# A change to a kernel

A Trainium2 kernel in Tile. Each change is traced through the code before it is run; then its result is given, and at the end why.

## The inputs

From the reference program:

~~~python
D_MODEL = 2048
BATCH = 1
SEQ = 128
DEPTH = 1
DEC_BATCH = 1
DEC_SEQ = 512
PAST_LEN = 256
GRID_W = 64
S5_WIDTH = D_MODEL // 2
S5_GROUP = 16
S5_GROUPS = S5_WIDTH // S5_GROUP
S5_STATE = 64
DT_MIN = 0.001
DT_MAX = 0.1
SC_WIDTH = D_MODEL // 4
SC_K = 3
CF_WIDTH = D_MODEL // 4
CF_K = 31
N_BRANCH = 3
SPLITS = (S5_WIDTH, S5_WIDTH + SC_WIDTH, S5_WIDTH + 2 * SC_WIDTH, S5_WIDTH + 3 * SC_WIDTH,
          S5_WIDTH + 3 * SC_WIDTH + 2 * CF_WIDTH)
IN_COLS = SPLITS[-1] + N_BRANCH * D_MODEL
N_KEYS = 128
N_EXPERTS = N_KEYS * N_KEYS
PEER_HEADS = 8
PEER_TOPK = 16
PEER_QDIM = 256
PEER_CHUNK = 128
ALPHA = (2 * DEPTH) ** 0.25
BETA = (8 * DEPTH) ** -0.25
LN_EPS = 1e-6
kernel_name = "hybrid_s5_conv_peer_diffusion_step"
_first_inputs = setup_inputs
_narrow_inputs = setup_inputs
~~~

The reference program's inputs, by name, type and shape:

~~~text
x_prompt: float32 [1, 128, 2048]
x_sample: float32 [1, 512, 2048]
state_ssm: float32 [1, 1, 2, 64, 64, 2]
c: float32 [1, 2048]
c_ctx: float32 [2048]
w_mod: float32 [1, 2048, 12288]
b_mod: float32 [1, 12288]
w_in: float32 [1, 2048, 9728]
s5_lam_re: float32 [1, 2, 64, 64]
s5_lam_im: float32 [1, 2, 64, 64]
s5_log_dt: float32 [1, 2, 64]
s5_b_re: float32 [1, 2, 64, 64, 16]
s5_b_im: float32 [1, 2, 64, 64, 16]
s5_c_re: float32 [1, 2, 64, 16, 64]
s5_c_im: float32 [1, 2, 64, 16, 64]
s5_d: float32 [1, 1024]
s5_w_glu: float32 [1, 1024, 1024]
sc_conv_w: float32 [1, 3, 512]
sc_conv_b: float32 [1, 512]
cf_conv_w: float32 [1, 31, 512]
cf_conv_b: float32 [1, 512]
cf_ln_g: float32 [1, 512]
cf_ln_b: float32 [1, 512]
w_pa: float32 [1, 1024, 2048]
w_pb: float32 [1, 512, 2048]
w_pc: float32 [1, 512, 2048]
w_o: float32 [1, 2048, 2048]
ln1_g: float32 [1, 2048]
ln1_b: float32 [1, 2048]
peer_w_q: float32 [1, 2048, 2048]
peer_k1: float32 [1, 128, 128]
peer_k2: float32 [1, 128, 128]
peer_u: float32 [1, 16384, 2048]
peer_v: float32 [1, 16384, 2048]
ln2_g: float32 [1, 2048]
ln2_b: float32 [1, 2048]
~~~

## The kernel

This version passes the check below. Parts that the changes do not touch are left out, as marked.

~~~python
# ... lines 1 to 3 stand in the diff
import concourse.tile as tile
from concourse import mybir
F32 = mybir.dt.float32
F32R = mybir.dt.float32r
I32 = mybir.dt.int32
U32 = mybir.dt.uint32
AF = mybir.ActivationFunctionType
ALU = mybir.AluOpType
AX = mybir.AxisListType
PSUM = bass.MemoryType.PSUM
DRAM = bass.MemoryType.DRAM
D = 2048
KT = 16
NT = 640
NP = 128
NL = 512
ALPHA = 2.0 ** 0.25
EPS = 1e-6
# ... lines 22 to 27 stand in the diff
    r = np.arange(128)
    c[:, C_ID:C_ID + 128] = np.eye(128)
    c[:, C_IOTA:C_IOTA + 128] = r[None]
# ... lines 31 to 36 stand in the diff
    t = np.arange(NL)
    r = (t // 64).astype(f)
    col = (t % 64).astype(f)
    nf = D // 4
    freq = (f(1.0) / np.power(f(10000.0), np.arange(nf, dtype=f) / f(nf))).astype(f)
    ar = r[:, None] * freq
    ac = col[:, None] * freq
    return np.concatenate([np.sin(ar), np.cos(ar), np.sin(ac), np.cos(ac)], -1).astype(f)
def pos_parts(p):
    tab = np.zeros((128, 1024), np.float32)
    tab[:8] = p[::64, :1024]
    tab[64:] = p[:64, 1024:]
    t = np.arange(NL)
    oh = np.zeros((128, NL), np.float32)
    oh[t // 64, t] = 1.0
    oh[64 + t % 64, t] = 1.0
    return tab, oh
def layout(i):
    A = lambda x: np.ascontiguousarray(x)
# ... lines 56 to 61 stand in the diff
    cc = np.stack([n["c_ctx"], n["c"][0]], -1)
    o["cT"] = A(cc.reshape(KT, 128, 2).transpose(1, 0, 2))
    wm = n["w_mod"][0].reshape(8, 2, 128, 24, 512)
    o["wmod"] = A(wm.transpose(3, 0, 2, 1, 4))
    o["bmod"] = A(np.broadcast_to(n["b_mod"][0], (2, 6 * D)))
    def colmajor(w, kt):
        k, c = w.shape
        w = w.reshape(k // (128 * kt), kt, 128, c // 128, 128)
        return A(w.transpose(3, 0, 2, 1, 4))
    o["win"] = colmajor(n["w_in"][0], 8)
    o["wglu"] = colmajor(n["s5_w_glu"][0], 8)
    o["wpa"] = colmajor(n["w_pa"][0], 8)
    o["wpbc"] = colmajor(np.concatenate([n["w_pb"][0], n["w_pc"][0]], 0), 8)
    o["wq"] = colmajor(n["peer_w_q"][0], 8)
    o["wo"] = A(n["w_o"][0].reshape(8, 2, 128, 4, 512).transpose(3, 0, 2, 1, 4))
    st = lambda x: x.transpose(0, 2, 1).reshape(128, 64)
    h0 = n["state_ssm"][0, 0]
    o["s5p"] = A(np.stack([
        st(n["s5_lam_re"][0]), st(n["s5_lam_im"][0]),
        st(np.broadcast_to(n["s5_log_dt"][0][:, :, None], (2, 64, 64))),
        st(h0[..., 0]), st(h0[..., 1])], 1))
    sb = lambda x: x.transpose(0, 2, 1, 3).reshape(128, 64, 16)
    o["s5b"] = A(np.stack([sb(n["s5_b_re"][0]), sb(n["s5_b_im"][0])], 1))
    sc = lambda x: x.transpose(0, 3, 1, 2).reshape(128, 64, 16)
    o["s5c"] = A(np.stack([sc(n["s5_c_re"][0]), sc(n["s5_c_im"][0])], 1))
    o["s5d"] = A(np.tile(n["s5_d"][0].reshape(64, 16).T, (8, 1)))
    o["scw"] = A(np.concatenate([n["sc_conv_w"][0], n["sc_conv_b"]], 0).reshape(4, 4, 128).transpose(2, 1, 0))
    cf = np.concatenate([n["cf_conv_w"][0], n["cf_conv_b"], n["cf_ln_g"], n["cf_ln_b"]], 0)
    o["cfw"] = A(cf.reshape(34, 4, 128).transpose(2, 1, 0))
    o["lnr"] = A(np.concatenate([n["ln1_g"], n["ln1_b"], n["ln2_g"], n["ln2_b"]], 0))
# ... lines 92 to 100 stand in the diff
    def __getitem__(self, i):
        p, kt, c = i
        return list.__getitem__(self, kt // 4)[p, kt % 4, c]
class Kern:
    def __init__(self, nc, tc, I, O):
        self.nc, self.tc, self.I, self.O = nc, tc, I, O
        self.raw_bufs, self.hl_bufs, self.fill = 2, 3, None
    def dump(self, name, ap):
        if name in self.O:
            self.nc.sync.dma_start(self.O[name], ap)
    def pool(self, name, side="left", space=None):
        kw = dict(space=space) if space is not None else dict(side=side, reuse_waits="tile")
        if space is PSUM:
            kw["reuse_waits"] = "tile"
        return self.tc.alloc_tile_pool(name=name, bufs=1, **kw)
    def close(self, *pools):
        for p in pools:
            p.release()
            if VERBOSE:
                p.print_usage()
    def setup(self):
        nc = self.nc
        self.dr = self.pool("dr", space=DRAM)
        self.cp = self.pool("const")
        self.wp = self.pool("stream")
        self.c = self.cp.tile([128, C_N], F32, name="cst")
        nc.sync.dma_start(self.c, self.I["cst"])
        self.ident = self.c[:, C_ID:C_ID + 128]
        self.iota = self.c[:, C_IOTA:C_IOTA + 128]
    def piece(self, src, shape, eng=None, rp=None, hl=None):
        nc = self.nc
        if not rp:
            raw = self.wp.tile([128] + shape, F32, name="wr", tag="wr", bufs=self.raw_bufs)
        else:
            raw = rp[0].tile([128] + shape, F32, name="wrx", tag="wrx", bufs=rp[1])
        nc.sync.dma_start(raw, src)
        h, l = hl or (self.wp.tile([128] + shape, F32R, name=n, tag=n, bufs=self.hl_bufs) for n in ("wh", "wl"))
        nc.scalar.copy(h, raw)
        (eng or nc.vector).tensor_sub(l, raw, h.bitcast(F32))
        return h, l
    def split(self, h, l, src):
        self.nc.scalar.copy(h, src)
        self.nc.vector.tensor_sub(l, src, h.bitcast(F32))
    def mod_init(self, lp, zp):
        nc = self.nc
        self.modc = self.cp.tile([128, 6, KT, 2], F32, name="modc")
        self.modr = self.dr.tile([2, 6, D], F32, name="modr")
# ... lines 148 to 158 left out
    def mod_chunk(self, n, ps, rp=None, tag="m", tb=4):
        nc = self.nc
        v, q = divmod(n, 4)
        acc = ps.tile([128, 512], F32, name="b", tag=tag, bufs=tb)
        for kp in range(8):
            if rp and kp in (1, 2, 4, 5, 6):
                raw = rp[0].tile([128, 2, 512], F32, name="wrx", tag="wrx", bufs=rp[1])
# ... lines 166 to 188 left out
        one = 1.0 if v in (1, 4) else 0.0
# ... lines 190 to 211 left out
    def ln_stats(self, pool, x):
        nc = self.nc
        st = pool.tile([128, 4, 6], F32, name="bst", tag="bst", bufs=2)
        for j in range(4):
            nc.vector.bn_stats(st[:, j, :], x[:, j * 512:(j + 1) * 512])
        mv = pool.tile([128, 2], F32, name="bmv", tag="bmv", bufs=2)
        nc.vector.bn_aggr(mv, st)
        return mv[:, 0:1], self.rstd(pool, mv[:, 1:2], [128, 1], "rs")
# ... lines 220 to 227 left out
            p = pool.tile([128, 512], F32, name="xp", tag="xp", bufs=1)
            nc.sync.dma_start(p, self.I["pos"][(b - 1) * 128:b * 128, s])
            nc.gpsimd.tensor_add(x[:, s], x[:, s], p)
    def modulate_T(self, pool, ps, xn, seq, v, h, l, t0, tag, tb):
        nc = self.nc
        for k4 in range(4):
            pt = ps.tile([128, 4, 128], F32, name="tp", tag=tag, bufs=tb)
            for k in range(4):
                kt = k4 * 4 + k
                nc.tensor.transpose(pt[:, k, :], xn[:, kt * 128:(kt + 1) * 128], self.ident)
            m = pool.tile([128, 4, 128], F32, name="mm", tag="t4", bufs=2)
            for k in range(4):
                kt = k4 * 4 + k
                sc, sh = (self.modc[:, i, kt, seq:seq + 1] for i in (v + 1, v))
                if k < 2:
                    nc.scalar.activation(m[:, k, :], pt[:, k, :], AF.Identity, scale=sc, bias=sh)
                else:
                    nc.vector.tensor_scalar(m[:, k, :], pt[:, k, :], sc, sh, op0=ALU.mult, op1=ALU.add)
            s = slice(k4 * 4, k4 * 4 + 4)
            self.split(h[:, s, t0:t0 + 128], l[:, s, t0:t0 + 128], m)
    def start(self):
# ... lines 249 to 254 left out
        raw = [slot(q, "xn", F32) for q in range(4)]
        self.xh, self.xl = Quarters(), Quarters()
# ... lines 257 to 261 left out
        ps = self.ps = self.pool("ps1", space=PSUM)
        tab = lp.tile([128, 1024], F32, name="ptab")
        oh = lp.tile([128, NL], F32, name="poh")
# ... lines 265 to 289 left out
        def quarter(q):
            T = []
# ... lines 292 to 307 left out
        X = [load(b) for b in range(3)]
# ... lines 309 to 313 left out
        def part(q):
            quarter(q)
            self.early.products(q)
        do = dict(b=block, t=turn, p=params, q=part)
        steps = dict(STEPS)
# ... lines 319 to 330 left out
        for _ in last:
# ... lines 332 to 354 left out
    def cmul(self, P, out, a, b, shape, tag, eng=None):
# ... lines 356 to 373 left out
        lr, li = prm[:, 0], prm[:, 1]
# ... lines 375 to 459 left out
        B = P.tile([128, 2, 4, 16], F32, name="tB", bufs=2)
        nc.sync.dma_start(B, self.I["s5b"][:, :, g0:g0 + 4, :])
        C = P.tile([128, 2, 4, 16], F32, name="tC", bufs=2)
# ... lines 463 to 468 left out
        sh = [128, 4, 8, 16]
# ... lines 470 to 488 left out
        kb = ps.tile([128, 4, 128], F32, name="m", tag="m", bufs=4)
# ... lines 490 to 514 left out
        acc = [ps.tile([128, 320], F32, name="a", tag="a", bufs=4) for _ in range(2)]
        hl = [self.piece(self.I["win"][ct, kh], [8, 128], None, kh and self.more) for kh in range(2)]
        self.mm_T(acc, hl, self.xh, self.xl, [(0, 320), (320, 320)], 8, self.fill)
        return acc
    def mm_T(self, acc, hl, xh, xl, cols, kpp, fill=None):
        nc = self.nc
        nk = len(hl) * kpp
        for kt in range(nk):
            h, l = hl[kt // kpp]
            h, l = h[:, kt % kpp, :], l[:, kt % kpp, :]
            for w, x, i in ((h, xh, 0), (h, xl, 1), (l, xh, 2)):
                for a, (c0, n) in zip(acc, cols):
                    nc.tensor.matmul(a, w, x[:, kt, c0:c0 + n], start=kt == 0 and i == 0, stop=kt == nk - 1 and i == 2)
            if fill and kt % 4 == 3:
                next(fill, None)
    def evac(self, out, acc, fn=AF.Copy):
        for j, a in enumerate(acc):
            self.nc.scalar.activation(out[:, j * 320:(j + 1) * 320], a, fn)
    def padded(self, P, pad, name, bufs=1):
# ... lines 534 to 579 left out
        ones = self.c[:, C_ONES:C_ONES + 128]
# ... lines 581 to 634 left out
    def s5_scan(self, P):
        nc = self.nc
        T, F = self.T, self.FIN
# ... lines 638 to 640 left out
        def step(e, q, src, dst, n, nm):
            A = self.A8[q]
            sh = [128, 2, 2, 64]
# ... lines 644 to 664 left out
        st = P.tile([128, 2, 64], F32, name="st")
        self.cmul(P, (st[:, 0], st[:, 1]), (self.A3[:, 0], self.A3[:, 1]), (F[:, 0], F[:, 1]), [128, 64], "cf", nc.gpsimd)
        nc.gpsimd.dma_start(self.O["state"], st)
    def s5_out(self, P, ps, j):
# ... lines 669 to 674 left out
        for h in range(2):
            C = P.tile([128, 2, 4, 128], F32, name="C", tag="bt", bufs=2)
            nc.sync.dma_start(C, self.Cx_d[2 * j + h])
            p = ps.tile([NSLOT, 4, 128], F32, name="m", tag="m", bufs=4)
            for g in range(4):
                G = j * 8 + h * 4 + g
# ... lines 681 to 702 left out
    def project(self):
        nc = self.nc
        ps = self.ps
        self.U_d = self.dr.tile([8, 128, 8, NSLOT], F32, name="U_d")
        self.ya_d = self.dr.tile([8, 128, NT], F32, name="ya_d")
        P = self.pool("prep", side="right")
        self.more = (P, 2)
# ... lines 710 to 713 left out
        P = self.pool("s5", side="right")
        self.more = (P, 1)
        self.T = P.tile([128, NSLOT, 2, 64], F32, name="T")
# ... lines 717 to 728 left out
        self.more = (cv, 2)
        self.conv_branches(cv, ps)
        self.more = None
        self.close(cv)
        self.glp = self.pool("glu", side="right")
        G = self.glp
# ... lines 735 to 739 left out
        for _ in self.fill:
# ... lines 741 to 747 left out
    def merge(self):
        nc = self.nc
        ps = self.pool("ps2", space=PSUM)
        P = self.pool("branch")
# ... lines 752 to 766 left out
        self.hp = self.pool("h2T", side="right")
        self.hh = self.hp.tile([128, KT, NT], F32R, name="hh")
        self.hl = self.hp.tile([128, KT, NT], F32R, name="hl")
        G = self.pool("gated", side="right")
        for dt in range(KT):
            pa = self.piece(self.I["wpa"][dt, 0], [8, 128])
            pb = self.piece(self.I["wpbc"][dt, 0], [8, 128])
            m = G.tile([128, NT], F32, name="mg", tag="mg", bufs=2)
            for i, (p, s, k0) in enumerate(((pa, slice(0, 8), 0), (pb, slice(0, 4), 8), (pb, slice(4, 8), 12))):
                acc = [ps.tile([128, 320], F32, name="a", tag="a", bufs=8) for _ in range(2)]
                n = s.stop - s.start
                self.mm_T(acc, [(p[0][:, s], p[1][:, s])], yh[:, k0:k0 + n], yl[:, k0:k0 + n], cols, n)
                for a, (c0, w) in zip(acc, cols):
                    c = slice(c0, c0 + w)
                    g = G.tile([128, w], F32, name="gt", tag="gt", bufs=5)
                    nc.sync.dma_start(g, self.g_d[i * 16 + dt][:, c])
                    if i == 0:
                        nc.vector.tensor_mul(m[:, c], a, g)
                    else:
                        nc.vector.tensor_mul(g, a, g)
# ... lines 787 to 793 stand in the diff
        self.nc.sync.dma_start(t, src.to_broadcast([128, 512]))
        return t
    def wo(self, blocks, X, M, ps, eng=None):
        nc = self.nc
# ... lines 798 to 804 stand in the diff
                        self.x_rows(M, b, X[b])
                for n in range(2):
                    wh, wl = self.piece(self.I["wo"][n2 * 2 + n, kp], [2, 512], eng,
                                        (self.xp, 2) if n and kp else None)
                    for b in blocks:
                        for k in range(2):
                            for q, (m, w) in enumerate(((self.hh, wh), (self.hh, wl), (self.hl, wh))):
                                nc.tensor.matmul(acc[n, b], m[:, 2 * kp + k, b * 128:b * 128 + 128], w[:, k, :],
                                                 start=kp + k + q == 0,
                                                 stop=kp == 7 and k == 1 and q == 2)
            for n in range(2):
                s = slice((n2 * 2 + n) * 512, (n2 * 2 + n) * 512 + 512)
                for b in blocks:
                    g = self.rows(M, self.modr[min(b, 1), 2:3, s], "r1")
                    t = M.tile([128, 512], F32, name="gy", tag="gy", bufs=1)
                    nc.vector.tensor_mul(t, acc[n, b], g)
                    nc.vector.scalar_tensor_tensor(X[b][:, s], X[b][:, s], ALPHA, t, op0=ALU.mult, op1=ALU.add)
    def norms(self, blocks, X, T, ps):
        nc = self.nc
        for b in blocks:
            x = X[b]
# ... lines 826 to 840 stand in the diff
        c0 = min(blocks) * 128
# ... lines 842 to 848 stand in the diff
            for b in blocks:
# ... lines 850 to 856 stand in the diff
            q = self.xp.tile([128, 384], F32, name="q", tag="q", bufs=2)
            nc.scalar.copy(q[:, :w], acc[:, :w])
            if last:
# ... lines 860 to 865 stand in the diff
        for n in range(4):
            s = slice(n * 512, n * 512 + 512)
            for j, (a, o0, o1) in enumerate(((m, ALU.subtract, ALU.mult), (q, ALU.mult, ALU.add))):
                g = rows[j][:, s] if rows else self.rows(T, self.I["lnr"][r + j:r + j + 1, s], tag)
                self.nc.vector.scalar_tensor_tensor(x[:, s], x[:, s], a, g, op0=o0, op1=o1)
    def top16(self, vals, idx, src):
        v = self.nc.vector
        v.max(vals[:, 0:8], src)
        v.max_index(idx[:, 0:8], vals[:, 0:8], src)
# ... lines 875 to 887 stand in the diff
        v2 = V.rearrange("p (h two) k -> p h two k", two=2)
# ... lines 889 to 898 stand in the diff
        v.tensor_scalar(au[:, 0], SE, 4, None, op0=ALU.logical_shift_right)
        v.tensor_scalar(au[:, 1], SE, 15, None, op0=ALU.bitwise_and)
        v.tensor_copy(ab, au)
        for j in range(2):
# ... lines 903 to 909 stand in the diff
        nc.scalar.activation(g, g, AF.Exp)
        sm = T.tile([128, 8], F32, name="sm", tag="sm", bufs=1)
# ... lines 912 to 1134 stand in the diff
        self.l1 = [M.tile([128, D], F32, name="l1%d" % j) for j in range(2)]
        for j, t in enumerate(self.l1):
            nc.sync.dma_start(t, self.I["lnr"][j:j + 1].to_broadcast([128, D]))
        self.wo(A, X, M, ps)
        self.norms(A, X, M, ps)
# ... lines 1140 to 1179 stand in the diff
        self.P = kern.pool("early")
        self.acc = [[ps.tile([128, 320], F32, name="a", tag="a", bufs=4) for _ in range(2)] for _ in range(2)]
    def products(self, q):
        k, nc = self.k, self.k.nc
        if q % 2 == 0:
            self.w = [k.piece(k.I["win"][28 + ct, q // 2], [8, 128],
                              hl=[self.P.tile([128, 8, 128], F32R, name=n, tag=n, bufs=2) for n in ("eh", "el")])
                      for ct in range(2)]
        for ct in range(2):
            h, l = self.w[ct]
            for kt in range(q * 4, q * 4 + 4):
                for i, (w, x) in enumerate(((h, k.xh), (h, k.xl), (l, k.xh))):
                    for j, a in enumerate(self.acc[ct]):
                        nc.tensor.matmul(a, w[:, kt % 8, :], x[:, kt, j * 320:j * 320 + 320],
                                         start=kt + i == 0, stop=kt == 15 and i == 2)
        if q == 3:
            for ct in range(2):
                k.gate(ct, self.acc[ct])
            k.ngates = 2
# ... lines 1199 to 1205 left out
def kernel(**inputs):
# ... lines 1207 to 1210 left out
    I = {k[3:]: nc.dram_tensor(k, a.shape, mybir.dt.from_np(a.dtype), kind="ExternalInput").ap()
         for k, a in arrays.items()}
    O = {k: nc.dram_tensor("out_" + k, s, F32, kind="ExternalOutput").ap()
# ... lines 1214 to 1217 left out
    y, st = r["out_y"], r["out_state"]
    return (y[None, :NP], y[None, NP:],
            np.ascontiguousarray(st.reshape(2, 64, 2, 64).transpose(0, 3, 1, 2))[None, None])
~~~

## The check

Each version is built for the chip and then run in the instruction-level simulator with its race detector on. The run must end, and the outputs must be finite and agree with the reference within bounds. A version can fail by a data race, a semaphore race, a deadlock, NaN or inf, wrong values, a read of memory that it has not written, or a refusal by the build. The simulator fills memory that was never written with NaN and refuses most reads of bytes that still belong to an earlier tile. Tile gives a tile its slot at its first write; tiles of one tag take their slots in the order in which the code first writes them, while other ready work may be reordered; a deadlock over slots is found when the kernel is built.

## Change 1, to the kernel above

~~~diff
--- before.py
+++ after.py
@@ -1,3 +1,4 @@
+import contextlib
 import math
 import numpy as np
 import concourse.bass as bass
@@ -22,6 +23,11 @@
 NSLOT = 80
 C_ID, C_IOTA, C_LOW, C_UP, C_ONES = 0, 128, 256, 384, 512
 C_N = 640
+C_LS, C_LI, C_IDP, C_ONE = 0, 128, 256, 384
+CH = 256
+K0 = 24
+NCH = 64
+NE = 16384
 VERBOSE = False
 def consts():
     c = np.zeros((128, C_N), np.float32)
@@ -31,6 +37,14 @@
     c[:, C_LOW:C_LOW + 128] = (r[:, None] // 16) < (r[None] // 16)
     c[:, C_UP:C_UP + 128] = (r[:, None] // 16) > (r[None] // 16)
     c[:, C_ONES:C_ONES + 128] = 1.0 / 512
+    return c
+def list_consts():
+    c = np.zeros((128, 512), np.float32)
+    r = np.arange(128)
+    c[:, C_LS:C_LS + 128] = r[:, None] < r[None]
+    c[:, C_LI:C_LI + 128] = r[:, None] <= r[None]
+    c[:, C_IDP:C_IDP + 128] = r[None] * 128 + r[:, None] + 1
+    c[:, C_ONE:C_ONE + 128] = 1.0
     return c
 def grid_pos():
     f = np.float32
@@ -56,6 +70,7 @@
     n = {k: np.asarray(v) for k, v in i.items()}
     o = {}
     o["cst"] = consts()
+    o["cl"] = list_consts()
     o["pos"] = grid_pos()
     o["ptab"], o["poh"] = pos_parts(o["pos"])
     o["x"] = A(np.concatenate([n["x_prompt"][0], n["x_sample"][0]], 0))
@@ -92,9 +107,9 @@
     o["k12"] = A(np.stack([n["peer_k1"][0].T, n["peer_k2"][0].T], 1))
     o["pu"] = A(n["peer_u"][0])
     o["pv"] = A(n["peer_v"][0])
-    o["put"] = A(n["peer_u"][0].reshape(128, 128, 2, 8, 128).transpose(0, 2, 4, 3, 1))
+    o["nul"] = np.zeros((1, 128), np.float32)
+    o["end"] = np.full((1, 1), NE, np.int32)
     return o
-UPS = (2, 2, 1, 0)
 STEPS = ((2, "b0"), (5, "b1"), (8, "t0"), (10, "b2"), (13, "t1"), (16, "b3"), (19, "t2"), (22, "b4"), (25, "t3"),
          (28, "t4"), (29, "p"), (31, "q0"), (39, "q1"), (57, "q2"))
 class Quarters(list):
@@ -787,7 +802,7 @@
                         nc.vector.tensor_add(m[:, c], m[:, c], g)
             self.split(self.hh[:, dt], self.hl[:, dt], m)
         self.close(G, P, ps)
-    XB = 5
+    XB = 4
     rb = 2
     def rows(self, P, src, tag):
         t = P.tile([128, 512], F32, name=tag, tag=tag, bufs=self.rb)
@@ -798,7 +813,7 @@
         for b in blocks:
             X[b] = self.xp.tile([128, D], F32, name="x", tag="x8", bufs=self.XB)
         for n2 in range(2):
-            acc = {(n, b): ps.tile([128, 512], F32, name="a", tag="a", bufs=6) for n in range(2) for b in blocks}
+            acc = {(n, b): ps.tile([128, 512], F32, name="a", tag="a", bufs=7) for n in range(2) for b in blocks}
             for kp in range(8):
                 if n2 == 0 and kp == 4:
                     for b in blocks:
@@ -826,15 +841,10 @@
             self.affine_ln(T, x, 0, rows=self.l1)
             nc.scalar.dma_start(self.x1_d[b], x)
             self.ln_rows(T, x, x)
-            self.modulate_T(T, ps, x, min(b, 1), 3, self.hh, self.hl, b * 128, "m", 2)
-            if b:
-                continue
-            for n in range(4):
-                s = slice(n * 512, n * 512 + 512)
-                for v, op in ((4, ALU.mult), (3, ALU.add)):
-                    g = self.rows(T, self.modr[0, v:v + 1, s], "r1")
-                    nc.vector.tensor_tensor(x[:, s], x[:, s], g, op=op)
-            nc.scalar.dma_start(self.h2_d, x)
+            self.modulate_T(T, ps, x, min(b, 1), 3, self.hh, self.hl, b * 128, "a", 7)
+            t = slice(b * 128, b * 128 + 128)
+            for j, m in enumerate((self.hh, self.hl)):
+                nc.sync.dma_start(self.h2_d[b, j], m[:, :, t].bitcast(F32))
     def queries(self, blocks, ps):
         nc = self.nc
         S = {b: self.xp.tile([128, 16, 128], F32, name="S", tag="x8", bufs=self.XB) for b in blocks}
@@ -842,7 +852,7 @@
         off = {b: b * 128 - c0 for b in blocks}
         w = len(blocks) * 128
         def scores(ct, q):
-            sp = ps.tile([128, 4, 128], F32, name="sp", tag="a", bufs=6)
+            sp = ps.tile([128, 4, 128], F32, name="sp", tag="a", bufs=7)
             for b in blocks:
                 nc.tensor.matmul(sp[:, off[b] // 128, :], q[:, off[b]:off[b] + 128], self.k12[:, ct % 2, :],
                                  start=True, stop=True)
@@ -850,7 +860,7 @@
                 nc.scalar.copy(S[b][:, ct, :], sp[:, off[b] // 128, :])
         last = None
         for ct in range(16):
-            acc = ps.tile([128, 512], F32, name="a", tag="a", bufs=6)
+            acc = ps.tile([128, 512], F32, name="a", tag="a", bufs=7)
             hl = [self.piece(self.I["wq"][ct, kh], [8, 128], nc.gpsimd, (self.xp, 2) if kh else None)
                   for kh in range(2)]
             self.mm_T([acc[:, :w]], hl, self.hh, self.hl, [(c0, w)], 8)
@@ -860,6 +870,9 @@
                 scores(*last)
             last = ct, q
         scores(*last)
+        for b in blocks:
+            if b != self.order[0]:
+                nc.scalar.dma_start(self.S_d[b], S[b])
         return S
     def affine_ln(self, T, x, r, tag="r1", rows=None):
         m, q = self.ln_stats(T, x)
@@ -875,13 +888,18 @@
         v.match_replace(src, vals[:, 0:8], src, -3.0e38)
         v.max(vals[:, 8:16], src)
         v.max_index(idx[:, 8:16], vals[:, 8:16], src)
-    def choose(self, T, ps, b, S):
-        nc = self.nc
+    def choose(self, b, S=None):
+        nc, T, ps = self.nc, self.C, self.psm
         v = nc.vector
+        if S is None:
+            S = T.tile([128, 16, 128], F32, name="S", tag="S", bufs=1)
+            nc.sync.dma_start(S, self.S_d[b])
         V = T.tile([128, 16, 16], F32, name="V", tag="V", bufs=1)
         IX = T.tile([128, 16, 16], U32, name="IX", tag="IX", bufs=1)
         for c in range(16):
             self.top16(V[:, c], IX[:, c], S[:, c])
+            if c % 2:
+                yield
         IF = T.tile([128, 16, 16], F32, name="IF", tag="IF", bufs=1)
         v.tensor_copy(IF, IX)
         sh = [128, 8, 16, 16]
@@ -889,10 +907,12 @@
         f2 = IF.rearrange("p (h two) k -> p h two k", two=2)
         cand = T.tile(sh, F32, name="cand", tag="Gs", bufs=1)
         v.tensor_add(cand, v2[:, :, 0][:, :, :, None].to_broadcast(sh), v2[:, :, 1][:, :, None, :].to_broadcast(sh))
+        yield
         TV = T.tile([128, 8, 16], F32, name="TV", tag="TV", bufs=1)
         SE = T.tile([128, 8, 16], U32, name="SE", tag="SE", bufs=1)
         for h in range(8):
             self.top16(TV[:, h], SE[:, h], cand[:, h].rearrange("p a b -> p (a b)"))
+            yield
         I12 = T.tile([128, 3, 128], F32, name="I12", tag="I12", bufs=1)
         ab = T.tile([128, 2, 8, 16], F32, name="ab", tag="ab", bufs=1)
         au = T.tile([128, 2, 8, 16], U32, name="au", tag="au", bufs=1)
@@ -903,7 +923,9 @@
             oh = T.tile(sh, F32, name="oh", tag="Gs", bufs=1)
             v.tensor_tensor(oh, ab[:, j][:, :, :, None].to_broadcast(sh),
                             self.iota[:, :16][:, None, None, :].to_broadcast(sh), op=ALU.is_equal)
+            yield
             v.tensor_mul(oh, oh, f2[:, :, j][:, :, None, :].to_broadcast(sh))
+            yield
             v.tensor_reduce(I12[:, j].rearrange("p (h k) -> p h k", k=16), oh, axis=AX.X, op=ALU.add)
         g = I12[:, 2].rearrange("p (h k) -> p h k", k=16)
         v.tensor_sub(g, TV, TV[:, :, 0:1].to_broadcast([128, 8, 16]))
@@ -912,223 +934,257 @@
         v.tensor_reduce(sm, g, axis=AX.X, op=ALU.add)
         v.reciprocal(sm, sm)
         v.tensor_mul(g, g, sm[:, :, None].to_broadcast([128, 8, 16]))
-        self.dump("I12_%d" % b, I12)
-        if b == 0:
-            idx = self.ip.tile([128, 128], I32, name="idx")
-            t = T.tile([128, 128], F32, name="it", tag="ab", bufs=1)
-            v.scalar_tensor_tensor(t, I12[:, 0], 128.0, I12[:, 1], op0=ALU.mult, op1=ALU.add)
-            v.tensor_copy(idx, t)
-            gg = self.ip.tile([128, 128], F32, name="gg")
-            v.tensor_copy(gg, I12[:, 2])
-            self.idx, self.gg = idx, gg
-            return
+        yield
         it = T.tile([128, 3, 128], F32, name="itT", tag="itT", bufs=1)
-        p = ps.tile([128, 3, 128], F32, name="g", tag="m", bufs=2)
+        p = ps.tile([128, 3, 128], F32, name="g", tag="m", bufs=1)
         for j in range(3):
             nc.tensor.transpose(p[:, j, :], I12[:, j], self.ident)
         nc.scalar.copy(it, p)
-        gr = T.tile([128, 128, 2], F32R, name="gr", tag="IF", bufs=1)
-        v.tensor_copy(gr[:, :, 0], it[:, 2])
-        v.tensor_sub(gr[:, :, 1], it[:, 2], gr[:, :, 0].bitcast(F32))
-        gr = gr.bitcast(F32)
-        pend = []
-        def products(n, oh, dd, st, pace):
-            p = ps.tile([128, 2, 2, 128], F32, name="g", tag="m", bufs=2)
+        cnt = T.tile([128, 4, 128], F32, name="cnt", tag="cnt", bufs=1)
+        for n in range(32):
+            if n % 8 == 0:
+                st = T.tile([128, 128, 32], F32, name="Gs", tag="Gs", bufs=1)
+            oh = T.tile([128, 4, 128], F32, name="oh", tag="oa", bufs=2)
+            dd = T.tile([128, 4, 128], F32, name="dd", tag="od", bufs=2)
+            p = ps.tile([128, 4, 128], F32, name="g", tag="m", bufs=1)
+            for j in range(4):
+                k1, k2, w = (it[:, i, n * 4 + j:n * 4 + j + 1] for i in range(3))
+                v.tensor_scalar(oh[:, j], self.iota, k2, None, op0=ALU.is_equal)
+                v.tensor_scalar(dd[:, j], self.iota, k1, w, op0=ALU.is_equal, op1=ALU.mult)
+                nc.tensor.matmul(p[:, j], oh[:, j], dd[:, j], start=True, stop=True)
+            nc.scalar.copy(st[:, :, n % 8 * 4:n % 8 * 4 + 4], p.rearrange("j t i -> j i t"))
+            yield
+            if n % 8 == 7:
+                nc.scalar.dma_start(self.G_d[b][:NE].rearrange("(i j) t -> j i t", j=128)
+                                    [:, :, n // 8 * 32:n // 8 * 32 + 32], st)
+                v.tensor_reduce(cnt[:, n // 8], st, axis=AX.X, op=ALU.add)
+                yield
+        f = T.tile([128, 128], F32, name="f", tag="f", bufs=1)
+        v.tensor_reduce(f, cnt.rearrange("p q i -> p i q"), axis=AX.X, op=ALU.add)
+        v.tensor_scalar(f, f, 0.0, None, op0=ALU.is_gt)
+        n2 = T.tile([128, 2], F32, name="n2", tag="n2", bufs=1)
+        for j in range(2):
+            v.tensor_reduce(n2[:, j:j + 1], f, axis=AX.X, op=ALU.add)
+        v.tensor_mul(f, f, self.cst(C_IDP))
+        L = T.tile([128, 128], F32, name="L", tag="L", bufs=1)
+        yield
+        for r in range(16):
+            s = slice(r * 8, r * 8 + 8)
+            v.max(L[:, s], f)
+            if r < 15:
+                v.match_replace(f, L[:, s], f, 0.0)
+            if r % 4 == 3:
+                yield
+        li = T.tile([128, 128], I32, name="li", tag="li", bufs=1)
+        v.tensor_scalar(li, L, -1.0, None, op0=ALU.add)
+        nc.scalar.dma_start(self.L_d[b][:NE].rearrange("(p j) o -> p (j o)", j=128), li)
+        e = ps.tile([128, 4], F32, name="g", tag="m", bufs=1)
+        nc.tensor.matmul(e[:, 0:2], self.cst(C_LI), n2, start=True, stop=True)
+        nc.tensor.matmul(e[:, 2:4], self.cst(C_ONE), n2, start=True, stop=True)
+        eu = T.tile([128, 4], U32, name="eu", tag="eu", bufs=2)
+        v.tensor_copy(eu, e)
+        lu = T.tile([128, 2], U32, name="lu", tag="lu", bufs=1)
+        v.tensor_scalar(lu[:, 0:1], eu[:, 0:1], 127, None, op0=ALU.bitwise_and)
+        v.tensor_scalar(lu[:, 1:2], eu[:, 0:1], 7, None, op0=ALU.logical_shift_right)
+        lf = T.tile([128, 3], F32, name="lf", tag="lf", bufs=1)
+        v.tensor_copy(lf[:, 0:2], lu)
+        v.tensor_scalar(lf[:, 2:3], n2[:, 0:1], -1.0, 128.0, op0=ALU.mult, op1=ALU.add)
+        oh = T.tile([128, 4, 128], F32, name="oh", tag="oa", bufs=2)
+        v.tensor_scalar(oh[:, 0], self.iota, lf[:, 0:1], None, op0=ALU.is_equal)
+        v.tensor_scalar(oh[:, 1], self.iota, lf[:, 1:2], lf[:, 2:3], op0=ALU.is_equal, op1=ALU.mult)
+        p = ps.tile([128, 128], F32, name="g", tag="m", bufs=1)
+        nc.tensor.matmul(p, oh[:, 0], oh[:, 1], start=True, stop=True)
+        nc.scalar.copy(oh[:, 2], p)
+        yield
+        p = ps.tile([128, 128], F32, name="g", tag="m", bufs=1)
+        nc.tensor.matmul(p, oh[:, 2], self.cst(C_ONE), start=True, stop=True)
+        nc.scalar.copy(oh[:, 3], p)
+        p = ps.tile([128, 128], F32, name="g", tag="m", bufs=1)
+        nc.tensor.matmul(p, self.cst(C_LI), oh[:, 2], start=True, stop=False)
+        nc.tensor.matmul(p, oh[:, 3], self.cst(C_LS), start=False, stop=True)
+        v.scalar_tensor_tensor(f, p, -1.0, self.cst(C_IDP), op0=ALU.add, op1=ALU.add)
+        si = T.tile([128, 128], I32, name="si", tag="si", bufs=2)
+        v.tensor_scalar(si, f, float(NE), None, op0=ALU.min)
+        self.lists[b] = dict(place=si, count=eu, rows=T.tile([128, 128], I32, name="ix", tag="ix", bufs=2),
+                             tab=T.tile([128, 128], I32, name="iu", tag="iu", bufs=2))
+        for c in range(2):
+            self.entries(b, c)
+        yield
+    def cst(self, c):
+        return self.cl[:, c:c + 128]
+    def indirect(self, out, table, idx):
+        self.nc.gpsimd.indirect_dma_start(out=out, out_offset=None, in_=table,
+                                          in_offset=bass.IndirectOffsetOnAxis(ap=idx, axis=0))
+    def entries(self, b, c):
+        l = self.lists[b]
+        for n in (2 * c, 2 * c + 1):
+            self.indirect(l["rows"][:, n:n + 1], self.L_d[b], l["place"][:, n:n + 1])
+        s = slice(2 * c, 2 * c + 2)
+        self.nc.vector.tensor_scalar(l["tab"][:, s], l["rows"][:, s], NE - 1, None, op0=ALU.min)
+    def gather_u(self, b, c):
+        for j in range(2):
+            self.indirect(self.ur[(2 * c + j) % 4], self.I["pu"], self.lists[b]["tab"][:, 2 * c + j:2 * c + j + 1])
+    def gather_v(self, b, c, j):
+        self.indirect(self.vr[j], self.I["pv"], self.lists[b]["tab"][:, 2 * c + j:2 * c + j + 1])
+    def gather_g(self, b, c):
+        for j in range(2):
+            self.indirect(self.gr[:, j], self.G_d[b], self.lists[b]["rows"][:, 2 * c + j:2 * c + j + 1])
+    def load_x(self, i):
+        for j in range(2):
+            self.nc.sync.dma_start(self.xs[i % 2][j].bitcast(F32), self.h2_d[self.order[i], j])
+    def weigh(self):
+        nc = self.nc
+        p = self.bank()[:, :256].rearrange("p (j t) -> p j t", j=2)
+        for j in range(2):
+            nc.tensor.transpose(p[:, j], self.t[:, j * 128:j * 128 + 128], self.ident)
+        nc.vector.tensor_mul(self.w, p, self.gr)
+        nc.scalar.copy(self.Wh, self.w)
+        nc.vector.tensor_sub(self.Wl, self.w, self.Wh.bitcast(F32))
+    def split_v(self, i):
+        nc = self.nc
+        h, l = self.vh[i % 3], self.vl[i % 3]
+        src = self.vr[i // 2][:, i % 2 * 1024:i % 2 * 1024 + 1024]
+        nc.scalar.copy(h, src)
+        (nc.gpsimd if i == 3 else nc.vector).tensor_sub(l, src, h.bitcast(F32))
+    def down(self, u, first):
+        i, d = divmod(u, 2)
+        j, d = i // 2, i % 2 * 2 + d
+        s = slice(u % 2 * 512, u % 2 * 512 + 512)
+        h, l = self.vh[i % 3][:, s], self.vl[i % 3][:, s]
+        for n, (w, x) in enumerate(((self.Wh, h), (self.Wh, l), (self.Wl, h))):
+            self.nc.tensor.matmul(self.acc[:, d], w[:, j], x, start=first and j == 0 and n == 0, stop=j == 1 and n == 2,
+                                  skip_group_check=True)
+    def bank(self):
+        self.nbank += 1
+        return self.tb[self.nbank % 2]
+    SPLITS = {0: (0,), 1: (1,), 3: (2,), 5: (3,)}
+    DOWNS = {2: (0,), 3: (1, 2), 4: (3,), 5: (4, 5), 6: (6,), 7: (7,)}
+    def chunk(self, i, c, pending):
+        nc, b = self.nc, self.order[i]
+        self.nbank = 1
+        xh, xl = self.xs[i % 2]
+        if c + 2 < NCH:
+            self.entries(b, c + 2)
+        if c + 1 < NCH:
+            self.gather_u(b, c + 1)
+        if pending is None:
+            self.gather_g(b, c)
             for j in range(2):
-                i = nc.tensor.matmul(p[:, j], oh[:, 1, j], dd[:, j], start=True, stop=True)
-                if pace is not None:
-                    self.pause(i, pace)
-            s = st[:, :, n % 16 * 2:n % 16 * 2 + 2]
-            nc.scalar.copy(s, p[:, :, 0].rearrange("j t i -> j i t"))
-            v.tensor_add(s, s, p[:, :, 1].rearrange("j t i -> j i t"))
-            if n % 16 == 15:
-                nc.scalar.dma_start(self.G_d[:, (b - 1) * 4 + n // 16].rearrange("c j x -> j c x"),
-                                    st.rearrange("j (c i) t -> j c (i t)", i=4))
-        for n in range(64):
-            if n % 16 == 0:
-                st = T.tile([128, 128, 32], F32, name="Gs", tag="Gs", bufs=1)
-            t = slice(2 * n, 2 * n + 2)
-            sh = [128, 2, 2, 128]
-            oh = T.tile(sh, F32R, name="oh", tag="oa", bufs=2)
-            i = v.tensor_tensor(oh, self.iota[:, None, None, :].to_broadcast(sh),
-                                it[:, 0:2, t][:, :, :, None].to_broadcast(sh), op=ALU.is_equal)
-            if pend:
-                products(*pend.pop(), i)
-            dd = T.tile(sh, F32R, name="dd", tag="od", bufs=3)
-            v.tensor_mul(dd, oh[:, 0].bitcast(F32)[:, :, None, :].to_broadcast(sh),
-                         gr[:, t][:, :, :, None].to_broadcast(sh))
-            pend.append((n, oh, dd, st))
-        products(*pend.pop(), None)
-    def pause(self, i, after):
-        self.tc.add_manual_dep(i.ins, after.ins.name, mybir.DependencyInfo(
-            mybir.DependencyClass.NoSync, mybir.DependencyReason.DATA), reason="pace")
-    def gather_row(self, table, s):
-        r = self.gp.tile([128, D], F32, name="gr", tag="gr", bufs=2)
-        self.nc.gpsimd.indirect_dma_start(out=r, out_offset=None, in_=self.I[table],
-                                          in_offset=bass.IndirectOffsetOnAxis(ap=self.idx[:, s:s + 1], axis=0))
-        return r
-    def gathers(self):
-        nc = self.nc
-        x = self.gp.tile([128, D], F32, name="gx", tag="gx", bufs=1)
-        nc.sync.dma_start(x, self.h2_d)
-        ga = self.gp.tile([128, 128], F32, name="ga")
-        y = None
-        R = {}
-        for s in range(256 + 2):
-            if s >= 2:
-                r, q = R.pop(s - 2), (s - 2) % 128
-                if s - 2 < 128:
-                    i = nc.vector.scalar_tensor_tensor(r, r, 1.0, x, op0=ALU.mult, op1=ALU.mult, accum_out=ga[:, q:q + 1])
-                elif s - 2 == 128:
-                    nc.scalar.activation(ga, ga, AF.Gelu_apprx_tanh)
-                    nc.vector.tensor_mul(ga, ga, self.gg)
-                    y = self.gy = self.gp.tile([128, D], F32, name="gy", tag="gx", bufs=1)
-                    i = nc.vector.tensor_scalar(y, r, ga[:, 0:1], None, op0=ALU.mult)
-                else:
-                    i = nc.vector.scalar_tensor_tensor(y, r, ga[:, q:q + 1], y, op0=ALU.mult, op1=ALU.add)
-                self.pause(i, self.pace)
-            if s < 256:
-                R[s] = self.gather_row("pu" if s < 128 else "pv", s % 128)
+                self.gather_v(b, c, j)
+        def up(g):
+            h, l = self.uh[g % 3], self.ul[g % 3]
+            for k in range(2):
+                kt = 2 * g + k
+                for n, (x, w) in enumerate(((xh, h), (xh, l), (xl, h))):
+                    nc.tensor.matmul(self.a, x[:, kt], w[:, k], start=kt + n == 0, stop=kt == 15 and n == 2)
+        for g in range(8):
+            p = self.bank().rearrange("p (k e) -> p k e", k=2)
+            for k in range(2):
+                for j in range(2):
+                    kt = 2 * g + k
+                    nc.tensor.transpose(p[:, k, j * 128:j * 128 + 128],
+                                        self.ur[(2 * c + j) % 4][:, kt * 128:kt * 128 + 128], self.ident)
+            self.nc.scalar.copy(self.uh[g % 3], p)
+            nc.vector.tensor_sub(self.ul[g % 3], p, self.uh[g % 3].bitcast(F32))
+            if pending is not None:
+                if g == 0:
+                    self.weigh()
+                    self.gather_g(b, c)
+                for k in self.SPLITS.get(g, ()):
+                    self.split_v(k)
+                    if k % 2:
+                        self.gather_v(b, c, k // 2)
+            if g:
+                up(g - 1)
+            if pending is not None:
+                for u in self.DOWNS.get(g, ()):
+                    self.down(u, pending)
             yield
-    def advance(self, n):
-        for _ in range(n):
-            if self.done < 258:
-                next(self.steps)
-                self.done += 1
-                if self.done == 258:
-                    self.finish_context(self.gp, self.gy)
-    AHEAD = sorted([4 * n + 3 for n in range(32)] + [4 * n + 1 for n in range(2, 31, 2)] + [124, 125, 126])
-    def up(self, e, P, bufs, ps, tag, tb, eng=None, rp=None):
-        a = ps.tile([128, 512], F32, name="u", tag=tag, bufs=tb)
-        hl = [self.piece(self.I["put"][e, kh], [8, 128], eng, rp if kh else None) for kh in range(2)]
-        self.mm_T([a], hl, self.hh, self.hl, [(NP, NL)], 8)
-        t = P.tile([128, 512], F32, name="wt", tag="wt", bufs=bufs)
-        self.nc.scalar.activation(t, a, AF.Gelu_apprx_tanh)
-        return t
-    def weigh(self, e, t, P):
-        nc = self.nc
-        if e % 4 == 0:
-            self.Gt = self.Gp.tile([128, 16, 4, 32], F32, name="G", tag="G", bufs=2)
-            nc.sync.dma_start(self.Gt.rearrange("j b i t -> j b (i t)"), self.G_d[e // 4].rearrange("b j x -> j b x"))
-        t3 = t.rearrange("j (b t) -> j b t", t=32)
-        nc.vector.tensor_mul(t3, t3, self.Gt[:, :, e % 4, :])
-        s = e % 6
-        if s < 4:
-            h, l = (x[:, s * 4:s * 4 + 4, :NP] for x in (self.hh, self.hl))
-        else:
-            h, l = (P.tile([128, 4, 128], F32R, name=n, tag=n, bufs=2) for n in ("Wh", "Wl"))
-        t = t.rearrange("j (b t) -> j b t", t=128)
-        nc.scalar.copy(h, t)
-        self.pace = nc.vector.tensor_sub(l, t, h.bitcast(F32))
-        return h, l
-    def rows_of_v(self, n, d):
-        return [self.piece(self.I["pv"][(4 * n + 2 * p) * 128:(4 * n + 2 * p + 2) * 128, d * 512:d * 512 + 512]
-                           .rearrange("(e p) d -> p e d", p=128), [2, 512]) for p in range(2)]
-    def last_rows_of_v(self, d):
-        nc = self.nc
-        raw = self.gp.tile([128, 4, 512], F32, name="lv", tag="gr", bufs=2)
-        nc.sync.dma_start(raw, self.I["pv"][124 * 128:, d * 512:d * 512 + 512].rearrange("(e p) d -> p e d", p=128))
-        g = self.g2[:, d * 512:d * 512 + 512][:, None, :].to_broadcast([128, 2, 512])
-        r = []
-        for p in range(2):
-            x = raw[:, 2 * p:2 * p + 2]
-            nc.vector.tensor_mul(x, x, g)
-            h, l = (t[:, d * 4 + 2 * p:d * 4 + 2 * p + 2, NP:] for t in (self.hh, self.hl))
-            self.split(h, l, x)
-            r.append((h, l))
-        return r
-    def down(self, n, W, ps, V=None):
-        nc = self.nc
-        def part(tb, d, hl):
-            a = ps.tile([128, 512], F32, name="v", tag="v", bufs=6)
-            m = 0
-            for j in range(4):
-                h, l = hl[j // 2]
-                h, l = h[:, j % 2, :], l[:, j % 2, :]
-                wh, wl = W[4 * n + j]
-                for w, x in ((wh[:, tb], h), (wh[:, tb], l), (wl[:, tb], h)):
-                    nc.tensor.matmul(a, w, x, start=m == 0, stop=m == 11)
-                    m += 1
-            y = self.acc[:, tb, d * 512:d * 512 + 512]
-            if n == 0:
-                nc.scalar.copy(y, a)
-            else:
-                i = nc.vector.tensor_add(y, y, a)
-                if tb == 1:
-                    self.pace = i
-        if V is None:
-            hl = self.rows_of_v(n, 0)
-            for d in range(4):
-                nx = self.rows_of_v(n, d + 1) if d < 3 else None
-                for tb in range(4):
-                    part(tb, d, hl)
-                if n < 30:
-                    self.advance(1 if n else 0)
-                else:
-                    self.V31.append(self.last_rows_of_v(d))
-                    if d:
-                        self.residual(d - 1)
-                hl = nx
-            if n == 30:
-                self.residual(3)
-        else:
-            for tb in range(4):
-                for d in range(4):
-                    part(tb, d, V[d])
-                self.finish_latents(tb)
-    def residual_row(self):
-        self.g2 = self.gp.tile([128, D], F32, name="g2", tag="gx", bufs=1)
-        self.nc.sync.dma_start(self.g2, self.modr[1, 5:6, :].to_broadcast([128, D]))
-    def residual(self, d):
-        nc = self.nc
-        c = slice(d * 512, d * 512 + 512)
-        for tb in range(4):
-            x = self.gp.tile([128, 512], F32, name="fx", tag="r1", bufs=2)
-            nc.sync.dma_start(x, self.x1_d[tb + 1, :, c])
-            y = self.acc[:, tb, c]
-            nc.gpsimd.tensor_mul(y, y, self.g2[:, c])
-            nc.vector.scalar_tensor_tensor(y, x, ALPHA, y, op0=ALU.mult, op1=ALU.add)
-    def last_rows(self, t):
-        self.fr = [t.tile([128, D], F32, name="G", tag="G", bufs=2) for _ in range(2)]
-        for j, t in enumerate(self.fr):
-            self.nc.sync.dma_start(t, self.I["lnr"][2 + j:3 + j].to_broadcast([128, D]))
-    def finish_context(self, F, y):
-        nc = self.nc
-        x = F.tile([128, D], F32, name="fx", tag="gr", bufs=2)
-        nc.sync.dma_start(x, self.x1_d[0])
+        up(7)
+        nc.scalar.activation(self.t, self.a, AF.Gelu_apprx_tanh)
+    def last_chunk(self, pending):
+        self.nbank = 1
+        self.weigh()
+        for k in range(4):
+            self.split_v(k)
+            for u in (2 * k, 2 * k + 1):
+                self.down(u, pending)
+    def finish(self, i):
+        nc, b, F = self.nc, self.order[i], self.E
+        x = F.tile([128, D], F32, name="fx", tag="fx", bufs=1)
+        nc.sync.dma_start(x, self.x1_d[b])
         for n in range(4):
             s = slice(n * 512, n * 512 + 512)
-            nc.gpsimd.tensor_mul(y[:, s], y[:, s], self.rows(F, self.modr[0, 5:6, s], "r1"))
-            nc.vector.scalar_tensor_tensor(x[:, s], x[:, s], ALPHA, y[:, s], op0=ALU.mult, op1=ALU.add)
+            y = F.tile([128, 512], F32, name="gy", tag="gy", bufs=2)
+            nc.vector.tensor_mul(y, self.acc[:, n], self.rows(F, self.modr[min(b, 1), 5:6, s], "r1"))
+            nc.vector.scalar_tensor_tensor(x[:, s], x[:, s], ALPHA, y, op0=ALU.mult, op1=ALU.add)
         self.affine_ln(F, x, 2)
-        nc.scalar.dma_start(self.O["y"][:NP], x)
-    def finish_latents(self, tb):
-        nc = self.nc
-        x = self.acc[:, tb]
-        m, q = self.ln_stats(self.gp, x)
-        mq = self.gp.tile([128, 1], F32, name="mq", tag="mq", bufs=2)
-        nc.vector.scalar_tensor_tensor(mq, m, -1.0, q, op0=ALU.mult, op1=ALU.mult)
-        for n in range(4):
-            s = slice(n * 512, n * 512 + 512)
-            if n < (4, 4, 3, 1)[tb]:
-                nc.scalar.activation(x[:, s], x[:, s], AF.Identity, scale=q, bias=mq)
-                e = nc.gpsimd if n < (4, 4, 2, 1)[tb] else nc.vector
-                e.tensor_mul(x[:, s], x[:, s], self.fr[0][:, s])
-                e.tensor_add(x[:, s], x[:, s], self.fr[1][:, s])
-            else:
-                for a, g, o0, o1 in ((m, self.fr[0], ALU.subtract, ALU.mult), (q, self.fr[1], ALU.mult, ALU.add)):
-                    nc.vector.scalar_tensor_tensor(x[:, s], x[:, s], a, g[:, s], op0=o0, op1=o1)
-            nc.sync.dma_start(self.O["y"][(tb + 1) * 128:(tb + 2) * 128, s], x[:, s])
+        nc.scalar.dma_start(self.O["y"][b * 128:b * 128 + 128], x)
+    def experts(self):
+        nc, tc = self.nc, self.tc
+        E = self.E = self.pool("experts", side="right")
+        one = lambda shape, name, dt=F32: E.tile(shape, dt, name=name)
+        self.ur = [one([128, D], "ur%d" % j) for j in range(4)]
+        self.vr = [one([128, D], "vr%d" % j) for j in range(2)]
+        self.uh, self.ul = ([one([128, 2, CH], n + "%d" % j, F32R) for j in range(3)] for n in ("uh", "ul"))
+        self.xs = [[one([128, KT, 128], n + "%d" % j, F32R) for n in ("xh", "xl")] for j in range(2)]
+        self.t = one([128, CH], "t")
+        self.gr, self.w = one([128, 2, 128], "gr"), one([128, 2, 128], "w")
+        self.Wh, self.Wl = one([128, 2, 128], "Wh", F32R), one([128, 2, 128], "Wl", F32R)
+        self.vh, self.vl = ([self.wp.tile([128, 1024], F32R, name=n, tag=n, bufs=self.hl_bufs) for j in range(3)]
+                            for n in ("wh", "wl"))
+        ps = self.pool("ps5", space=PSUM)
+        self.acc = ps.tile([128, 4, 512], F32, name="acc")
+        self.tb = [ps.tile([128, 512], F32, name="tb%d" % j) for j in range(2)]
+        self.a = ps.tile([128, CH], F32, name="a")
+        pending = None
+        self.load_x(0)
+        for i, b in enumerate(self.order):
+            more = self.choose(self.order[i + 1]) if i < 4 else iter(())
+            self.gather_u(b, 0)
+            for c in range(K0):
+                for g, _ in enumerate(self.chunk(i, c, pending)):
+                    if g % 2:
+                        next(more, None)
+                if c == 0:
+                    if i:
+                        self.finish(i - 1)
+                    if i < 4:
+                        self.load_x(i + 1)
+                pending = c == 0
+            for _ in more:
+                pass
+            n = nc.values_load(self.lists[b]["count"][0:1, 2:3].bitcast(I32), min_val=0, max_val=NE,
+                               skip_runtime_bounds_check_because="it counts the ones among 16384 flags")
+            with contextlib.ExitStack() as st:
+                for c in range(K0, NCH):
+                    st.enter_context(tc.If(n > c * CH, name="more%d_%d" % (i, c)))
+                    for _ in self.chunk(i, c, False):
+                        pass
+            pending = False
+        self.last_chunk(pending)
+        self.finish(4)
+        self.close(ps, E)
     def peer(self):
         nc = self.nc
         self.x1_d = self.dr.tile([5, 128, D], F32, name="x1_d")
-        self.h2_d = self.dr.tile([128, D], F32, name="h2_d")
-        self.G_d = self.dr.tile([32, 16, 128, 128], F32, name="G_d")
+        self.h2_d = self.dr.tile([5, 2, 128, KT, 128], F32, name="h2_d")
+        self.S_d = self.dr.tile([5, 128, 16, 128], F32, name="S_d")
+        self.G_d = [self.dr.tile([NE + 128, 128], F32, name="G_d%d" % b) for b in range(5)]
+        self.L_d = [self.dr.tile([NE + 128, 1], I32, name="L_d%d" % b) for b in range(5)]
+        self.lists = {}
+        self.order = [2, 3, 4, 1, 0]
+        for b in range(5):
+            nc.sync.dma_start(self.G_d[b][NE:NE + 1], self.I["nul"])
+            nc.sync.dma_start(self.L_d[b][NE:NE + 1], self.I["end"])
         self.ip = self.pool("ids")
         self.k12 = self.ip.tile([128, 2, 128], F32, name="k12")
         nc.sync.dma_start(self.k12, self.I["k12"])
+        self.cl = self.ip.tile([128, 512], F32, name="cl")
+        nc.sync.dma_start(self.cl, self.I["cl"])
         self.xp = self.pool("rows", side="right")
         M = self.pool("wo", side="right")
+        self.psm = self.pool("psm", space=PSUM)
         ps = self.pool("ps3", space=PSUM)
         X = {}
         A, B = [2, 3, 4], [1, 0]
@@ -1140,40 +1196,15 @@
         self.wo(B, X, M, ps, nc.gpsimd)
         self.norms(B, X, M, ps)
         self.close(M)
-        C = self.pool("choose", side="right")
-        for blocks in (A, B):
-            S = self.queries(blocks, ps)
-            for b in blocks:
-                self.choose(C, ps, b, S[b])
-        H = self.pool("ahead")
-        self.t_d = self.dr.tile([len(self.AHEAD), 128, 512], F32, name="t_d")
-        for i, e in enumerate(self.AHEAD):
-            nc.scalar.dma_start(self.t_d[i], self.up(e, H, 2, ps, "a", 6, nc.gpsimd, (self.xp, 2)))
-        self.close(ps, H, C, self.xp)
-        ap = self.pool("acc", side="right")
-        self.acc = ap.tile([128, 4, D], F32, name="acc")
-        P = self.pool("W", side="right")
-        self.Gp = P
-        ps = self.pool("ps5", space=PSUM)
-        W = {}
-        self.gp = self.pool("gather")
-        self.steps, self.done = self.gathers(), 0
-        for e in range(128):
-            if e in self.AHEAD:
-                t = self.gp.tile([128, 512], F32, name="wt", tag="wt", bufs=2)
-                nc.sync.dma_start(t, self.t_d[self.AHEAD.index(e)])
-            else:
-                t = self.up(e, self.gp, 2, ps, "u", 2)
-            W[e] = self.weigh(e, t, P)
-            self.advance(1 if e < 6 else UPS[e % 4])
-            if e % 4 == 1 and e > 4:
-                if e == 125:
-                    self.residual_row()
-                    self.V31 = []
-                self.down(e // 4 - 1, W, ps)
-        self.last_rows(P)
-        self.down(31, W, ps, self.V31)
-        self.close(self.gp, ps, P, ap, self.ip, self.hp)
+        self.C = self.pool("choose")
+        S = self.queries(A, ps)
+        first = self.choose(self.order[0], S[self.order[0]])
+        for _ in first:
+            pass
+        self.queries(B, ps)
+        self.close(ps, self.xp, self.hp)
+        self.experts()
+        self.close(self.psm, self.C, self.ip)
 class Early:
     def __init__(self, kern, ps):
         self.k, self.ps = kern, ps
~~~

### Trace

1. The diff, in order.
   - Header and layout: constants `C_LS` to `C_ONE`, `CH=256`, `K0=24`, `NCH=64`; inputs `cl`, `nul` and `end` arrive, `put` goes.
   - `wo`, `norms`, `queries`: `XB` 5 to 4; PSUM tag `a` 6 to 7 banks; h2 goes to `h2_d[b, j]`; scores go to `S_d`.
   - `choose`: a generator that writes dense `G_d[b]`, a list `L_d[b]`, and index tiles `place`, `rows`, `tab`, `count`.
   - New `entries`, `gather_*`, `chunk`, `weigh`, `split_v`, `down`, `finish`, `experts`; nested `tc.If`.
   - `peer`: new DRAM tiles, a one-bank pool `psm`, and a new pool order.

2. PSUM. `psm` holds tag `m`, one bank. `ps3` holds seven `a` banks, so eight in all. `wo(A)` takes 2×3=6 accumulators and `modulate_T` uses the same tag. Later `ps5` holds `acc` (4 banks), two `tb` and one `a`: seven plus one. This closes at exactly eight.

3. Does `choose` build G correctly? `oh[slot, k2]` times `dd[slot, k1]·w` gives `p[k2, token, k1]`. The copy rearranges it to `st[j, i, t]`, and the DMA puts it in row `i*128+j`. With n=0 columns 0:4 are filled, with n=7 columns 28:32, then columns 0:32 leave; n=31 ends at column 127. `cnt[:, 0..3]` is complete before `f` is reduced.

4. Is the list right? `f` becomes id+1 where used. Sixteen `max` rounds write all 128 columns of `L`; `li` fills all 16384 rows below NE, and `end` fills row NE. Unused entries are −1.
   - `e[:,0:2]` with `C_LI` as stationary gives the inclusive sum E_p. The second `start=True` in that bank clears bits, not data, as the Trainium skill's PSUM page states, and nothing accumulates in columns 0:2 afterwards.
   - `oh[:,2]` is the histogram [lo, hi] of 128−n_p at E_p. `C_LI` sums over lo, and `oh[:,3]` with `C_LS` adds all smaller hi. Adding `C_IDP` −1 gives q.
   - So place = q + sum of (128−n_p) over E_p ≤ q. For q past the total this is at least 16384, clamped to NE. No −1 entry is addressed. `rows` then holds NE, whose G row is `nul`, while `tab` is clamped to 16383. Indices stay in bounds.

5. Chunk pipeline, i=0. `choose` ran `entries` for chunks 0 and 1 before `gather_u(b,0)`. At c=0, `entries(b,2)` fills columns 4:6 of `rows` and `tab`, and `gather_u(b,1)` fills `ur[2:4]`, while `ur[0:2]` are read; `pending is None` loads `gr` and both `vr`. At c=1, `weigh` uses `t` and `gr` of chunk 0, and only then does `gather_g(b,1)` overwrite `gr`. `split_v(1)` precedes the new `vr[0]`, and `split_v(3)` the new `vr[1]`. At c=63 neither `entries` nor `gather_u` runs; columns end at 127.

6. Could a `vh` slot be overwritten early? Split 3 at g=5 reuses `vh[0]`; its readers, downs 0 and 1, were issued at g=2 and g=3, and Tile orders the overwrite. Downs 6 and 7 follow at g=6 and g=7. Split 2 (g=3) precedes downs 4 and 5 (g=5). Closed.

7. Accumulation. `pending = c == 0` makes the chunk at c=1 the first: u=0..3 have j=0 and d=0..3, so each bank gets one start. At c=2 and later no start occurs, so the written bits add. The next block's c=0 has `pending=False` and completes the old block; `finish(i-1)` reads `acc` before c=1 starts anew. The last block goes through `last_chunk`, then `finish(4)`.

8. Skipped chunks. Each `If` is nested in its predecessor, so if the count stops at chunk m, `t`, `gr` and `vr` hold chunk m−1 whichever branch was taken. A prefetched `ur` is merely unused. `n` is column 2 of `eu`, the total from `C_ONE`. The 24 unconditional chunks are harmless for small n through the zero row.

9. Lists of successive blocks. `si`, `ix`, `iu` and `eu` have two slots; block i+2's tiles are first written while block i+1 runs, after every accessor of block i. `choose` yields about 65 times; 96 calls in 24 chunks plus the drain loop finish it before the next `gather_u`. `S_d` is written for 3, 4, 1, 0; block 2 uses its live `S`.

10. Operands. `a[token, expert]` is transposed to [expert, token] and multiplied by `gr` of that layout, one PSUM input. GpSimd's `tensor_sub` touches SBUF only. `load_x` moves F32 views, so no cast on `nc.sync`; values stored were already split. Whether the builder objects to an F32R operand filled through such a view, the Trainium skill does not say. The dependent gathers are ordered by Tile through the tiles and DRAM tiles they name.

11. Space while `queries(B)` runs, in bytes: const 3328, stream 32768, ids 3072, h2T 81920, rows 32768+8192+3072=44032, and `choose` about 48832. The sum is 213952 against about 212992 (208 KiB). The old peak, with `ahead`, was about 212256.
    - Is the 8192-byte `S` of `choose` live then? The first call is given `S[self.order[0]]`, so its own `S` is first written in `experts`, after `self.close(ps, self.xp, self.hp)`. Without it the peak is 205760, which fits.
    - If the pool's whole extent is reserved from opening, the total is about 960 over. The printed lines do not show which rule the allocator uses; the Trainium skill gives 208 KiB only approximately.
    - In `experts`: 88000 + about 116400 = about 204400. That fits.

12. Forecast. No arithmetic, ordering or slot fault was found. The riskiest new access is the indirect read through `place`, closed by `v.tensor_scalar(si, f, float(NE), None, op0=ALU.min)` and the written NE rows. The remaining risk is a space refusal from step 11, which depends on the extent of `choose`; the cut to `XB = 4` makes the peak fit when `S` is not yet placed. A pass is expected, without high confidence.

Verdict before the run: it passes the check (chance of passing: 60 in 100).

### Result

The version was refused by the build.

~~~text
ValueError: Not enough space for pool "choose" with 47.6875 kb per partition, max_allocated=0 in MemoryType.SB. There was 46.59375 kb per partition left
  Pool allocated at kernel.py:130
  line 1247, in kernel: build(nc, tc, I, O)
  line 1236, in build: k.close(k.wp, k.cp, k.dr)
  line 133, in close: p.release()
~~~

## Trying a fix

Step 11 found this: "choose" needs 47.6875 kb, its 48832 bytes with `S` counted, and 46.59375 kb was left. The whole extent is reserved, so 1120 bytes must go. `S` is dead once `top16` has read it, so `cnt` can take its slot and free 2048.

~~~diff
--- before.py
+++ after.py
@@ -941,5 +941,5 @@
             nc.tensor.transpose(p[:, j, :], I12[:, j], self.ident)
         nc.scalar.copy(it, p)
-        cnt = T.tile([128, 4, 128], F32, name="cnt", tag="cnt", bufs=1)
+        cnt = T.tile([128, 4, 128], F32, name="cnt", tag="S", bufs=1)
         for n in range(32):
             if n % 8 == 0:
~~~

The pool shrinks to 46784 bytes against 47712 left, so 928 remain; `experts` stays near 202400 in all. `cnt` is first written after the last read of its block's `S`, and the next block's `S` follows the reduction of `cnt`, so tag `S` cannot deadlock. The message came from pool placement, so later faults may be hidden: F32R operands filled through F32 views, the nested `tc.If`, or a race. A pass is somewhat likelier than not. Chance of passing: 64 in 100.

The patched version passed the check.

The pass confirms that freeing 2048 bytes is enough for every pool to be placed, and that no race or deadlock was reported behind the refusal on the paths run with these inputs; it was not run on a chip. The patch cures the shortage and keeps the whole change. It gives up one overlap: the next block's load of `S` now waits for the reduction of `cnt`, where before it waited only for the last use of the earlier `S`.

## Why change 1 failed

The rule comes from the refusal: a pool is placed as one extent that holds each of its tags at full slot count, even a tag first written later. Before the change "choose" needed 35872 bytes, with no `S`, `cnt` or index lists, and the peak with `ahead` was 212256. The cut to `XB = 4` returned 8192 and the removal of `ahead` 4096, together 12288; "choose" grew by 12960 and "ids" by 1024, together 13984.

On a chip. The build refuses this version, so no program exists and nothing reaches a chip.

The trace in hindsight. Step 11 went wrong. It formed a sum above the limit, 213952 against about 212992, and then excused the excess because `S` "is first written in `experts`, after `self.close(ps, self.xp, self.hp)`".

That carries the rule for a tile's slot, given at first write, over to the pool's extent, without any support. `self.C = self.pool("choose")` opens before `self.queries(B, ps)`, so the 8192 bytes of the `S` tag count from then on. The step stated the alternative and left it open, and step 12 forecast a pass all the same.

The trace's excess of 960 is 160 bytes short of the true one, a difference that the printed lines do not explain; either way the pool is too large. The old peak of 212256, which the step quoted, already counted whole pools and lay just under the limit. The pass of the patched version shows that `experts` fits beside the smaller "choose", in line with the step's conclusion for it.

To carry over. When a change adds tiles to a long-lived pool, add every tag of that pool, at its full slot count, to the pools open beside it, including tags first written only after those pools close. A sum above the limit is a refusal to forecast, however small the excess, not a doubt to excuse by first-write time.
